# A change to a kernel

A Trainium2 kernel in raw Bass. Each change is traced through the code before it is run; then its result is given, and at the end why.

## The inputs

From the reference program:

~~~python
D_MODEL = 1024
BATCH = 1
SEQ = 256
DEPTH = 2
N_MIXERS = 2
HEAD_DIM = 64
N_HEADS = D_MODEL // HEAD_DIM
ATTN_WIDTH = N_HEADS * HEAD_DIM
ROPE_THETA = 10000.0
NORM_EPS = 1e-6
NSA_KV_HEADS = 2
NSA_GROUP = N_HEADS // NSA_KV_HEADS
NSA_KV_WIDTH = NSA_KV_HEADS * HEAD_DIM
NSA_BRANCHES = 3
CMP_LEN = 32
CMP_STRIDE = 16
CMP_HIDDEN = 256
SLC_LEN = 64
SLC_TOP = 16
WIN_LEN = 512
NSA_IN = ATTN_WIDTH + 6 * NSA_KV_WIDTH + ATTN_WIDTH + NSA_BRANCHES * N_HEADS
SLC_Q_BLOCK = 32
WIN_Q_BLOCK = 128
DIL_PATTERNS = ((128, 1), (512, 4), (2048, 16))
DIL_GROUP_HEADS = (N_HEADS - 2 * (N_HEADS // 3), N_HEADS // 3, N_HEADS // 3)
DIL_IN = 4 * ATTN_WIDTH
DIL_Q_BLOCK = 32
CHUNK = 64
Q_BLOCK = 128
NEG_INF = -1e30
LN_EPS = 1e-5
RMS_EPS = 1e-6
MLA_HEADS = 8
MLA_Q_RANK = 384
MLA_KV_RANK = 256
MLA_NOPE = 64
MLA_ROPE = 32
MLA_V = 64
SWA_HEADS = 8
SWA_KV_HEADS = 2
SWA_WINDOW = 128
SWA_LEFT_CHUNKS = SWA_WINDOW // CHUNK
FOX_HEADS = 8
CK_HEADS = 8
CK_LEFT_CHUNKS = 8
def setup_inputs(seed=0):
    out = dict(first_inputs(seed))
    for name, value in second_inputs(seed + 1).items():
        if name != "x":
            out[name + "_2"] = value
    return out
def setup_inputs(seed=0):
    import zlib
    import numpy as np
    out = dict(_drawn_inputs(seed))
    spreads = {}
    factors = {'norm_g': 4.83,
     'ada_b': 4.11,
     'nsa_pe_k': 8.0,
     'nsa_pe_v': 8.0,
     'nsa_ck_w1': 3.87,
     'nsa_ck_w2': 3.81,
     'ab_q_norm_2': 8.0,
     'ab_kv_norm_2': 8.0,
     'ab_sinks_2': 8.0,
     'cd_rel_bias_2': 7.991}
    for name, (base, spread) in spreads.items():
        noise = np.random.default_rng([zlib.crc32(name.encode()), seed]).standard_normal(out[name].shape)
        drawn = base * np.exp(spread * noise) if base else spread * noise
        out[name] = jnp.asarray(drawn.astype(out[name].dtype))
    for name, factor in factors.items():
        out[name] = (out[name] * factor).astype(out[name].dtype)
    return out
~~~

## The kernel

This version passes the check below. Parts that the changes do not touch are left out, as marked.

~~~python
from contextlib import ExitStack
import numpy as np
import concourse.bass as bass
from concourse import mybir
P = 128
D = 1024
T = 256
NT = T // P
KT = D // P
H = 16
DH = 64
HALF = DH // 2
SLOTS = 2
SLOT = 3072
ADA_W = 512
ADA_K = KT // 2
EARLY = (2, 3, 0, 1)
# ... lines 18 to 27 left out
FF_STEPS = 22
NCMP = 15
EPS_RMS = 1e-6
EPS_LN = 1e-5
ALPHA = 4.0 ** 0.25
SCALE = DH ** -0.5
MLA_SCALE = 96 ** -0.5
# ... lines 35 to 52 left out
class Tally:
# ... lines 54 to 58 left out
    def done(self, ins, sem=None):
        sem = self.own if sem is None else sem
        self.mark(ins, sem)
        self.eng.wait_ge(sem, self.n[sem.name] + (0 if self.turns is None else self.turns * self.per[sem.name]))
# ... lines 63 to 69 left out
class Signals:
    def __init__(self, ctx, nc, stage, names):
        self.s = {n: ctx.enter_context(nc.semaphore(f"{stage}_{n}")) for n in names.split()}
# ... lines 73 to 79 left out
def two_stacks(nc, a, out):
    with ExitStack() as ctx:
        def sem(name):
            return ctx.enter_context(nc.semaphore(name))
        def stage(name, names):
            return Signals(ctx, nc, name, names)
# ... lines 86 to 97 left out
        tok = sb("tok", [P, NT, D])
# ... lines 99 to 129 left out
        tmp = sb("tmp", [P, 2, 512])
# ... lines 131 to 134 left out
        bstat = sb("bstat", [P, NT, 4, 6])
        mv = sb("mv", [P, NT, 2])
        kr = sb("kr", [P, NT, 32])
        var = sb("var", [P, NT])
        rstd = sb("rstd", [P, NT])
# ... lines 140 to 149 left out
        lse = sb("lse", [P, 1, NT * H], over="tmp")
# ... lines 151 to 153 left out
        G = [ctx.enter_context(nc.psum_tensor(f"G{i}", [P, 512], F32)) for i in range(4)]
        S = [ctx.enter_context(nc.psum_tensor(f"S{i}", [P, 512], F32)) for i in range(2)]
        TB = [ctx.enter_context(nc.psum_tensor(f"T{i}", [P, 512], F32)) for i in range(2)]
        SB = [S, G[0:2]]
# ... lines 158 to 178 left out
        squares = glse[:, 7, 0:4]
# ... lines 180 to 185 left out
        flat = tmp[:].rearrange("p a b -> p (a b)")
        landed = [sem(f"slot{i}_landed") for i in range(SLOTS)]
        hi_done, lo_done = sem("hi_done"), sem("lo_done")
        used = sem("used")
        x_loaded, tab_loaded, small_loaded = sem("x_loaded"), sem("tab_loaded"), sem("small_loaded")
        ident_loaded = sem("ident_loaded")
        c_loaded, cb_zero, cb_ready, mod_zero = sem("c_loaded"), sem("cb_zero"), sem("cb_ready"), sem("mod_zero")
        mod0_loaded, mod1_loaded, swa_loaded, ck_loaded = (sem(n) for n in ("mod0_loaded", "mod1_loaded", "swa_loaded", "ck_loaded"))
        vec_loaded, vec_used = [sem("vec0_loaded"), sem("vec1_loaded")], sem("vec_used")
        consts_set, stored = sem("consts_set"), sem("stored")
        mod1_used, swa_used = sem("mod1_used"), sem("swa_used")
# ... lines 197 to 203 stand in the diff
        proj = {n: stage(n, "full taken") for n in ("nsa_in", "dil_in", "ab_in", "uq", "ukv", "cd_in")}
        outp = stage("outp", "full taken")
        ffn = [stage(f"ffn{i}", "gu_hi gu_lo dn_hi dn_lo gu_full gate_sum up_sum silu_done hidden high act_ready tile0 alpha_set") for i in range(2)]
        att = stage("att", "scores maxes probs turns turned pv outs")
        nsa_s = stage("nsa", "pos_turned pos_taken cmp_sub cmp_summed kc_ready blocks hidden hidden_act hid_turned hid_taken hid8 kv_full kcT_ready vbd scored cmp_exp cmp_prob cmp_turned cmp_taken cmp_out cmp_added added rot_ready keys_ready gates_exp v_ready")
        dil_s = stage("dil", "rot_ready lse_in lse_out v_ready share")
        ab_s = stage("ab", "c_ready nope rot_ready v_ready squared sink_in sink_exp")
        cd_s = stage("cd", "f_in f_exp f_ln f_ready cum aug_ready flipped bias_ready v_ready")
# ... lines 212 to 215 left out
        split0, part0 = {}, {}
        n_split = n_part = 0
        for name, count in (("nsa_in", NSA_C), ("w1", 2), ("late", 2 * LATE_NSA), ("nsa_out", OUT_C),
                            ("dil_in", DIL_C), ("late_gate", 2 * (LATE - LATE_NSA)), ("dil_out", OUT_C), ("ab_in", AB_C), ("uq", 1), ("ukv", 1),
                            ("ab_out", OUT_C), ("ffn0", FF_STEPS), ("cd_in", CD_C), ("cd_out", OUT_C), ("ffn1", FF_STEPS)):
            first[name] = n_items
            n_items += count
            if name not in ("w1", "late", "late_gate"):
                split0[name] = n_split
# ... lines 225 to 229 left out
        w1_early = [u[:, :, 1792:2816].rearrange("p t (k w) -> p t k w", k=4), tok[:].rearrange("p t (k w) -> p t k w", k=4)]
# ... lines 231 to 233 left out
        def out_high(item):
# ... lines 235 to 237 left out
            part = (whi[0], None, whi[1], out_hi3)[item]
            return [part[:, 0:half], part[:, half:2 * half]]
        def out_low(item):
            half = OUT_K * OUT_W // 2
            part = (wlo[0], out_lo1, wlo[1], out_lo3)[item]
            return [part[:, 0:half], part[:, half:2 * half]]
        def out_tile(parts, k):
            return parts[k // 2][:, (k % 2) * OUT_W:(k % 2 + 1) * OUT_W]
        OUT_BANK = ((0, 1), (3, 2))
# ... lines 247 to 286 left out
        def late_parts(pe, c, bank):
            for half in range(2):
# ... lines 289 to 293 left out
                ins.then_inc(late["part"], 1)
# ... lines 295 to 297 left out
        def late_sum(dve, c, bank):
            dve.wait_ge(late["part"], 2 * c + 2)
            dve.tensor_tensor(late_dst[c], late_dst[c], bank[:], ALU.add).then_inc(late["summed"], 1)
# ... lines 301 to 333 left out
        def turn_pe(pe, name, ready=None, tile=None, only=None):
# ... lines 335 to 369 left out
        def turn_low(dve, name, tile=None, only=None):
            groups, _, t0, _, _ = turns[name]
            for g, (srcs, takes) in of_tile(groups, tile) if only is None else ((only, groups[only]),):
# ... lines 373 to 375 left out
                dve.tensor_tensor(low, turn_src(name, g, takes[0]), dst.bitcast(F32), ALU.subtract).then_inc(turn["low"], 1)
        def rotate(tl, dst, src, c, s, n, half, t, scratch, ready=None):
# ... lines 378 to 443 left out
        def att_dve(dve, tl, name, bias_of, scale_of, take, sink=None, between=None, behind=None):
# ... lines 445 to 447 left out
            for p in range(n // 2 + 2):
                for i in (2 * p, 2 * p + 1):
                    if i < n:
# ... lines 451 to 453 left out
                        s, bank, bias, h = scr[:, i % 4, :], SB[p % 2][i % 2], bias_of(i), i % H
                        if i >= H:
                            dve.wait_ge(att["probs"], 2 * (b0 + i - H) + 2)
                        least, scale = 3e38, scale_of(i)
# ... lines 458 to 481 left out
        def att_act(act_, name, sink=lambda i: False, between=None, behind=None):
            n, b0 = len(att_jobs[name]), att_base[name]
            for p in range(n // 2 + 1):
                for i in (2 * p, 2 * p + 1):
                    if i < n:
                        act_.wait_ge(att["maxes"], 2 * (b0 + i) + 2)
                        h, s = i % H, scr[:, i % 4, :]
                        act_.activation(s[:, 1:1 + P], s[:, 1:1 + P], ACT.Exp, bias=negmax[:, h, 0:1], scale=-1.0).then_inc(att["probs"], 1)
                        act_.activation(s[:, 1 + P:1 + SW], s[:, 1 + P:1 + SW], ACT.Exp, bias=negmax[:, h, 1:2],
                                        scale=-1.0).then_inc(att["probs"], 1)
# ... lines 492 to 621 left out
        def _(pool):
# ... lines 623 to 632 left out
            def rstd_of(i):
                for t in range(NT):
                    pool.wait_ge(norm["var"], 2 * i + t + 1)
                    pool.tensor_tensor(rstd[:, t:t + 1], var[:, t:t + 1], mhalf[:, t:t + 1], ALU.pow).then_inc(norm["rstd"], 1)
            def pitch_v(lo, n, src, ready):
                vx = v_pitched(lo, n)
                for t in range(NT):
                    pool.tensor_copy(vx[:, t, :, 0:DH], u[:, t, src:src + n * DH].rearrange("p (n d) -> p n d", n=n)).then_inc(ready, 1)
                pool.memset(vx[:, :, :, DH], 1.0).then_inc(ready, 1)
# ... lines 642 to 657 left out
            pool.wait_ge(proj["nsa_in"]["taken"], 2 * -(-(NSA_Q + D) // NSA_W))
# ... lines 659 to 679 left out
            def split_item(name):
                n = first[name] + 1
                pool.wait_ge(landed[n % 2], 16 * (n // 2 + 1))
                pool.wait_ge(used, split0[name] - 1)
# ... lines 684 to 689 left out
            for dst, lo in ((tok, 0), (rotk, D)):
                pool.wait_ge(proj["dil_in"]["taken"], 2 * ((lo + D) // DIL_W))
                rotate_all(dst, lo, flat, dil_s["rot_ready"])
            pool.wait_ge(proj["dil_in"]["taken"], 2 * (3 * D // DIL_W))
# ... lines 694 to 701 left out
            pool.wait_ge(proj["ab_in"]["taken"], 2 * AB_C)
# ... lines 703 to 716 left out
            pool.wait_ge(proj["cd_in"]["taken"], 2 * CD_C)
# ... lines 718 to 730 left out
        def _(pe):
# ... lines 732 to 735 left out
            def gemm_chunk(name, st, m, j, w, n_k=KT, before_tile=None, between=None):
# ... lines 737 to 739 left out
                for t in range(NT):
# ... lines 741 to 749 left out
                    ins.then_inc(st["full"] if t == 0 else used, 1)
# ... lines 751 to 754 left out
            def gemm(name, st, count, w, before, turn_name, ready, banks_free=None, between=None, behind=None):
# ... lines 756 to 763 left out
                pe.wait_ge(*turned_tile(turn_name, 0))
# ... lines 765 to 780 left out
                pe.wait_ge(*turned_tile(turn_name, 1))
                for j in range(2):
                    chunk_part(j, 1, range(KT)).then_inc(used, 1)
# ... lines 784 to 795 left out
            def wide(name, st, k0, k_n, w, free):
# ... lines 797 to 799 left out
                for t in range(NT):
                    for half in range(2):
# ... lines 802 to 806 left out
                        ins.then_inc(st["full"] if (t, half) != (1, 1) else used, 1)
# ... lines 808 to 812 left out
            def ffn_pe(name, st):
# ... lines 814 to 824 left out
                def down(b, s, start, stop):
# ... lines 826 to 834 left out
                    ins.then_inc(used, 1)
# ... lines 836 to 845 left out
            def turn_half(i, first_, ready, value):
                pe.wait_ge(ready, value)
                for g in (first_, first_ + 1):
                    turn_pe(pe, f"o{i}", only=g)
            def project_out(i, name, half_ready, all_ready, next_turn, next_ready, early=True):
                l0 = turns[f"o{i}"][3]
                def item(n, t, low_):
                    half, late_half = n // 2, n % 2
                    bank = G[OUT_BANK[half][t]]
                    if name in APART and n == 1:
                        pe.wait_ge(item_low, APART.index(name) + 1)
# ... lines 857 to 869 left out
                item(0, 0, 1).then_inc(used, 1)
# ... lines 871 to 874 left out
                item(0, 1, 2).then_inc(used, 1)
# ... lines 876 to 880 left out
                pe.matmul(S[0][:, 0:P], ident, ident, start=True, stop=True).then_inc(used, 1)
                item(2, 1, 4).then_inc(used, 1)
                turn_pe(pe, next_turn, next_ready, 0)
                item(3, 1, 4).then_inc(outp["full"], 1)
            def norm_tiles(i, per_tile=2):
                def ready(g):
                    if i < 5:
                        if g % per_tile == 0:
                            pe.wait_ge(norm["ready"], norm_ready(i) - 1 + g // per_tile)
                    else:
                        pe.wait_ge(*((norm["ready"], norm_ready(i) - 1 + g // 2) if g % 2 else (norm["half"], norm_half(i) + 1 + g // 2)))
# ... lines 892 to 895 left out
            for b in range(len(EARLY)):
# ... lines 897 to 902 left out
                ins.then_inc(early["part"], 1)
# ... lines 904 to 944 left out
            pe.wait_ge(st["taken"], 2 * -(-(NSA_Q + D) // NSA_W))
# ... lines 946 to 1023 left out
            gemm("dil_in", proj["dil_in"], DIL_C, DIL_W, 0, "h1", norm_tiles(1), 4)
            pe.wait_ge(proj["dil_in"]["taken"], 2 * DIL_C)
# ... lines 1026 to 1048 left out
            gemm("ab_in", proj["ab_in"], AB_C, AB_W, 0, "x0", norm_tiles(2), 8, between=latents_turn)
# ... lines 1050 to 1100 left out
            gemm("cd_in", proj["cd_in"], CD_C, CD_W, 0, "x1", norm_tiles(6), behind=flip_behind)
            pe.wait_ge(cd_s["aug_ready"], 1)
            pe.wait_ge(proj["cd_in"]["taken"], 2 * CD_C)
# ... lines 1104 to 1116 left out
        def _(sc_e):
# ... lines 1118 to 1123 left out
            def high(name, q, j, cols):
                n0, k0 = first[name], split0[name]
                n = n0 + j
                sc_e.wait_ge(landed[n % 2], q * 16 + 16 * (n // 2 + 1))
                if not isinstance(q, int) or k0 + 2 * q + j >= 2:
                    sc_e.wait_ge(used, q * 2 + (k0 + j - 1))
                raw = ring[:, n % 2, 0:cols]
                if name in HALVED:
                    for half in range(2):
                        at = slice(half * cols // 2, (half + 1) * cols // 2)
                        sc_e.copy(whi[(k0 + j) % 2][:, at], raw[:, at]).then_inc(hi_done, 1)
                else:
                    sc_e.copy(whi[(k0 + j) % 2][:, 0:cols], raw).then_inc(hi_done, 1)
            def high_out(name, item):
                n = first[name] + item
                sc_e.wait_ge(landed[n % 2], 16 * (n // 2 + 1))
                if item == 0:
                    sc_e.wait_ge(used, split0[name] - 1)
                raw, parts = ring[:, n % 2, 0:OUT_K * OUT_W], out_high(item)
                if item == 1:
                    for half, part in enumerate(parts):
                        at = half * OUT_K * OUT_W // 2
                        ins = sc_e.copy(part, raw[:, at:at + OUT_K * OUT_W // 2])
# ... lines 1147 to 1149 left out
            def take_chunk(name, st, q, j, w, silu=False):
                at = q * (2 * w) + j * w
                for t in range(NT):
                    if t == 0:
                        sc_e.wait_ge(st["full"], q * 2 + j + 1)
                    else:
                        sc_e.wait_ge(used, q * 2 + (split0[name] + j + 1))
                    dst = u[:, t, at:at + w] if isinstance(at, int) else u[:, t, bass.ds(at, w)]
                    if silu:
                        sc_e.activation(dst, bank_of(name, j, t)[:, 0:w], ACT.Silu).then_inc(st["taken"], 1)
                    else:
                        sc_e.copy(dst, bank_of(name, j, t)[:, 0:w]).then_inc(st["taken"], 1)
            def project_in(name, turn_name, count, w, before_last=None, silu_from=None, behind=None):
                st = proj[name]
                high(name, 0, 0, KT * w)
                if name == "cd_in":
                    high(name, 0, 1, KT * w)
# ... lines 1167 to 1172 stand in the diff
                looped = min(silu_from, count - (2 if behind is not None else 0)) // 2 if count > 4 else 1
                if looped > 1:
                    with sc_e.Fori(1, looped) as q:
                        high(name, q, 0, KT * w)
                        take_chunk(name, st, q - 1, 1, w)
                        high(name, q, 1, KT * w)
                        take_chunk(name, st, q, 0, w)
                for q in range(looped, count // 2):
                    high(name, q, 0, KT * w)
                    take_chunk(name, st, q - 1, 1, w, 2 * q - 1 >= silu_from)
                    if behind is not None and q == count // 2 - 1:
                        behind()
                    high(name, q, 1, KT * w)
                    take_chunk(name, st, q, 0, w, 2 * q >= silu_from)
# ... lines 1187 to 1192 stand in the diff
                    turn_act(sc_e, f"o{i}", only=1)
                sc_e.wait_ge(att["scores"], att_base[att_last] + len(att_jobs[att_last]))
                high_out(name, 2)
# ... lines 1196 to 1201 stand in the diff
                        n = 2 * t + half
                        if n < 3:
                            sc_e.wait_ge(st["full"], n + 1)
                        else:
                            sc_e.wait_ge(used, split0[name] + 1)
                        sc_e.copy(u[:, t, at + half * w:at + (half + 1) * w], G[n][:, 0:w]).then_inc(st["taken"], 1)
                    if behind is not None:
                        behind(t)
            def ffn_act(name, turn_name, st):
                n0, k0 = first[name], split0[name]
                gu, dn = slice(0, 2 * KT * P), slice(2 * KT * P, 3 * KT * P)
                def high_gu(q, b, peeled=False):
                    sc_e.wait_ge(landed[b], q * 16 + 16 * (n0 // 2 + 1))
                    if peeled:
                        sc_e.wait_ge(used, k0 + b - 1)
# ... lines 1217 to 1219 left out
                def high_dn(q, b):
                    sc_e.wait_ge(used, q * 2 + (k0 + b - 1))
# ... lines 1222 to 1225 left out
                def high_act(q, b):
                    sc_e.wait_ge(st["hidden"], q * 2 + b + 1)
                    sc_e.copy(acth[:, b, :], act[:, b, :]).then_inc(st["high"], 1)
                high_gu(0, 0, True)
                turn_act(sc_e, turn_name, 0)
# ... lines 1231 to 1233 left out
                turn_act(sc_e, turn_name, 1)
                silu(0, 0)
                high_act(0, 0)
                with sc_e.Fori(1, FF_STEPS // 2) as q:
# ... lines 1238 to 1245 left out
                silu(FF_STEPS // 2 - 1, 1)
                high_act(FF_STEPS // 2 - 1, 1)
            def nsa_high(m):
                high("nsa_in", m // 2, m % 2, KT * NSA_W)
            def nsa_take(m):
# ... lines 1251 to 1254 left out
                for t in range(NT):
                    if t == 0:
                        sc_e.wait_ge(proj["nsa_in"]["full"], m + 1)
                    else:
                        sc_e.wait_ge(used, split0["nsa_in"] + m + 1)
# ... lines 1260 to 1300 left out
            sc_e.activation(gate[:], u[:, :, 2816:2864], ACT.Exp, scale=-1.0).then_inc(nsa_s["gates_exp"], 1)
# ... lines 1302 to 1330 left out
            for g in range(3):
                cols = slice(offs[g] * DH, offs[g + 1] * DH)
                ins = sc_e.activation(tok[:, 1, cols], tok[:, 1, cols], ACT.Copy, scale=share[:, 1, g:g + 1])
# ... lines 1334 to 1336 left out
            def latent_squares():
                sc_e.wait_ge(proj["ab_in"]["taken"], 4)
                for i, (lo, w) in enumerate(((0, 384), (384, 256))):
                    for t in range(NT):
                        sc_e.activation(tok[:, t, lo:lo + w], u[:, t, lo:lo + w], ACT.Square,
                                        accum_out=squares[:, 2 * i + t:2 * i + t + 1]).then_inc(ab_s["squared"], 1)
            def latents_taken():
                high("uq", 0, 0, 3 * 768)
                turn_act(sc_e, "ab_c")
            project_in("ab_in", "x0", AB_C, AB_W, latents_taken, behind=latent_squares)
            high("ukv", 0, 0, 2 * 1024)
# ... lines 1348 to 1367 left out
            ffn_act("ffn0", "f0", ffn[0])
            def forget_gate():
                sc_e.wait_ge(cd_s["f_in"], 1)
                sc_e.activation(fox[:, 1, :], fox[:, 1, :], ACT.Exp, scale=-1.0).then_inc(cd_s["f_exp"], 1)
                sc_e.wait_ge(cd_s["f_exp"], 1)
                sc_e.activation(fox[:, 1, :], fox[:, 1, :], ACT.Ln, bias=1.0).then_inc(cd_s["f_ln"], 1)
            project_in("cd_in", "x1", CD_C, CD_W, behind=forget_gate)
            high_out("cd_out", 0)
            turn_act(sc_e, "cd_rot")
# ... lines 1377 to 1382 stand in the diff
            done = tl.done
            TT, STT, TS = dve.tensor_tensor, dve.scalar_tensor_tensor, dve.tensor_scalar
            def note(signal):
                done(dve.tensor_copy(scm[:, 0:1], mv[:, 0, 0:1]), signal)
            def low(name, q, j, cols):
                n, k = first[name] + j, split0[name] + j
                raw = ring[:, n % 2, 0:cols]
                if name in HALVED:
                    for half in range(2):
                        at = slice(half * cols // 2, (half + 1) * cols // 2)
                        dve.wait_ge(hi_done, q * 4 + (part0[name] + 2 * j + half + 1))
                        TT(wlo[k % 2][:, at], raw[:, at], whi[k % 2][:, at].bitcast(F32), ALU.subtract).then_inc(lo_done, 1)
                    return
                dve.wait_ge(hi_done, q * 2 + (part0[name] + j + 1))
                TT(wlo[k % 2][:, 0:cols], raw, whi[k % 2][:, 0:cols].bitcast(F32), ALU.subtract).then_inc(lo_done, 1)
            def moments(src, t, pieces, layer_norm, eps):
                for c, piece in enumerate(src):
                    done(dve.bn_stats(bstat[:, t, c, :], piece))
                done(dve.bn_aggr(mv[:, t, :], bstat[:, t, 0:pieces, :]))
                v, mean = var[:, t:t + 1], mv[:, t, 0:1]
                if layer_norm:
                    done(TS(v, mv[:, t, 1:2], eps, None, ALU.add), norm["var"])
                else:
                    done(STT(v, mean, mean, mv[:, t, 1:2], ALU.mult, ALU.add))
                    done(TS(v, v, eps, None, ALU.add), norm["var"])
            vec_n = [0]
            def next_vec():
                v = vec_n[0]
                vec_n[0] += 1
                dve.wait_ge(vec_loaded[v % 2], 16 * (v // 2 + 1))
                return vec[:, v % 2, :]
# ... lines 1414 to 1421 stand in the diff
                for half, sig in enumerate((norm["half"], norm["ready"])):
                    cols = slice(half * 512, (half + 1) * 512)
                    done(STT(x[:, t, cols], x[:, t, cols], rstd[:, t:t + 1], b[:, cols], ALU.mult, ALU.add), sig)
            def layer_norm(i, g, b, pieces, t):
                moments([], t, pieces, True, EPS_LN)
                done(STT(x[:, t, :], x[:, t, :], mv[:, t, 0:1], g, ALU.subtract, ALU.mult))
                dve.wait_ge(norm["rstd"], 2 * i + t + 1)
                scale_halves(i, b, t)
            def set_pair(p, o, summed, r):
                done(dve.reciprocal(r.unsqueeze(3), summed))
                dst = tok[:, :, 2 * p * DH:(2 * p + 2) * DH].rearrange("p t (j d) -> p j t d", j=2)
                done(TT(dst, o, over(r, 3, DH), ALU.mult), att["outs"])
            def low_quarters(name, item, quarters):
                n, w = first[name] + item, OUT_K * OUT_W // 4
                dve.wait_ge(hi_done, part0[name] + item + 1)
                for quarter in quarters:
                    at, within = quarter * w, (quarter % 2) * w
                    ins = TT(out_low(item)[quarter // 2][:, within:within + w], ring[:, n % 2, at:at + w],
                             out_high(item)[quarter // 2][:, within:within + w].bitcast(F32), ALU.subtract)
                if quarters[-1] == 3:
                    ins.then_inc(lo_done, 1)
            def set_gated(p, o, summed, r):
                set_pair(p, o, summed, r)
                cols = slice(2 * p * DH, (2 * p + 2) * DH)
                done(TT(tok[:, :, cols], tok[:, :, cols], u[:, :, 3 * D + 2 * p * DH:3 * D + (2 * p + 2) * DH], ALU.mult))
            def low_out(name, item):
# ... lines 1448 to 1450 left out
                if item == 1:
                    for half in range(2):
                        at = half * OUT_K * OUT_W // 2
                        ins = TT(lo[half], raw[:, at:at + OUT_K * OUT_W // 2], hi[half].bitcast(F32), ALU.subtract)
                else:
                    hi, lo = ((whi[0], None, whi[1], out_hi3)[item], (wlo[0], None, wlo[1], out_lo3)[item])
                    ins = TT(lo[:, 0:OUT_K * OUT_W], raw, hi[:, 0:OUT_K * OUT_W].bitcast(F32), ALU.subtract)
                ins.then_inc(lo_done, 1)
            def project_out(i, name, gatev, between, finish, turn_name, early=True, low_first=2):
# ... lines 1460 to 1469 left out
                if gatev is None:
                    done(TS(alpha_ident, ident, ALPHA, None, ALU.mult), ffn[i - 2]["alpha_set"])
                low_out(name, 3)
                def evict(n, t, half):
                    dve.wait_ge(outp["full"], 4 * i + n + 1)
                    cols = slice(half * OUT_W, (half + 1) * OUT_W)
                    y, part = G[OUT_BANK[half][t]][:], x[:, t, cols]
                    if gatev is None:
# ... lines 1478 to 1485 stand in the diff
                evict(2, 1, 0)
                between()
                turn_low(dve, turn_name, 0)
                evict(3, 1, 1)
                finish(1)
            gu, dn = slice(0, 2 * KT * P), slice(2 * KT * P, 3 * KT * P)
            def low_ffn(st, q, b, part, what):
                dve.wait_ge(st[what + "_hi"], q * 2 + b + 1)
                TT(wlo[b][:, part], ring[:, b, part], whi[b][:, part].bitcast(F32), ALU.subtract).then_inc(st[what + "_lo"], 1)
            def ffn_dve(i, name, turn_name):
                st = ffn[i]
                turn_low(dve, turn_name, 1)
# ... lines 1498 to 1500 left out
                def hidden(q, b):
                    dve.wait_ge(st["gu_full"], q * 4 + 2 * b + 1)
                    dve.tensor_reduce(gsum[:, b, :], S[b][:].rearrange("p (h t) -> p t h", h=2), AX.X, ALU.add).then_inc(st["gate_sum"], 1)
                    dve.wait_ge(st["gu_full"], q * 4 + 2 * b + 2)
                    dve.tensor_reduce(act[:, b, :], TB[b][:].rearrange("p (h t) -> p t h", h=2), AX.X, ALU.add).then_inc(st["up_sum"], 1)
                    dve.wait_ge(st["up_sum"], q * 2 + b + 1)
                    dve.wait_ge(st["silu_done"], q * 2 + b + 1)
                    TT(act[:, b, :], act[:, b, :], sil[:, b, :], ALU.mult).then_inc(st["hidden"], 1)
                    dve.wait_ge(st["high"], q * 2 + b + 1)
                    TT(actl[:, b, :], act[:, b, :], acth[:, b, :].bitcast(F32), ALU.subtract).then_inc(st["act_ready"], 1)
                hidden(0, 0)
                with dve.Fori(1, FF_STEPS // 2) as q:
                    low_ffn(st, q, 0, gu, "gu")
                    hidden(q - 1, 1)
                    low_ffn(st, q, 0, dn, "dn")
                    low_ffn(st, q, 1, gu, "gu")
                    hidden(q, 0)
# ... lines 1518 to 1532 stand in the diff
                        lows(0)
                        turn_low(dve, turn_name, 0)
                        lows(1)
            def weave_out(name, i, out_name):
                def behind(p):
                    if p < 2:
                        weave_draw(dve, name, 2 * p)
                        weave_draw(dve, name, 2 * p + 1)
                    if p == 8:
# ... lines 1542 to 1544 left out
            def attention(name, bias_of, take, scale=lambda i: SCALE, sink=None, between=None, behind=None):
                att_dve(dve, tl, name, bias_of, scale, take, sink, between, behind)
            dve.wait_ge(x_loaded, 16)
            for t in range(NT):
                moments([x[:, t, c * 512:(c + 1) * 512] for c in range(2)], t, 2, False, EPS_RMS)
            gain0 = next_vec()
            dve.wait_ge(mod0_loaded, 16)
            def early_sum(b):
                dve.wait_ge(early["part"], b + 1)
                part = mod0[:, EARLY[b] * ADA_W:(EARLY[b] + 1) * ADA_W]
                TT(part, part, S[b % 2][:], ALU.add).then_inc(early["summed"], 1)
                dve.wait_ge(early["full"], b + 1)
                return part
            for b in range(2):
                part, cols = early_sum(b), slice(b * ADA_W, (b + 1) * ADA_W)
                done(STT(part, G[b][:], 1.0, gain0[:, cols], ALU.add, ALU.mult), vec_used if b == 1 else None)
                for t in range(NT):
                    if b == 0:
                        dve.wait_ge(norm["rstd"], t + 1)
                    done(STT(tok[:, t, cols], x[:, t, cols], rstd[:, t:t + 1], part, ALU.mult, ALU.mult))
# ... lines 1565 to 1567 left out
            for b in range(2, 4):
                early_sum(b)
                cols = slice((b - 2) * ADA_W, (b - 1) * ADA_W)
                for t in range(NT):
                    done(TT(tok[:, t, cols], tok[:, t, cols], G[b][:], ALU.add), early["taken"])
# ... lines 1573 to 1631 left out
            def compressed_max():
                dve.wait_ge(nsa_s["scored"], 1)
                for t in range(NT):
                    part = slice(t * H * NCMP, (t + 1) * H * NCMP)
# ... lines 1636 to 1647 left out
            def compressed_out(e):
# ... lines 1649 to 1652 left out
                done(TT(tmp[:, 0, :].rearrange("p (h d) -> p h d", h=8), G[3][:].rearrange("p (h d) -> p h d", h=8),
                        over(gates[:, t, g * 8:(g + 1) * 8, 0], 2, DH), ALU.mult), nsa_s["cmp_summed"])
            def take_gated(p, o, summed, r):
                branch, q = 1 + p // (H // 2), p % (H // 2)
                done(dve.reciprocal(r.unsqueeze(3), summed))
                done(TT(r, r, gates[:, :, 2 * q:2 * q + 2, branch].rearrange("p t j -> p j t"), ALU.mult))
                if branch == 1:
                    dst = tok[:, :, 2 * q * DH:(2 * q + 2) * DH].rearrange("p t (j d) -> p j t d", j=2)
                    done(TT(dst, o, over(r, 3, DH), ALU.mult), att["outs"])
                else:
                    if q >= 2:
                        dve.wait_ge(nsa_s["added"], q - 1)
                    done(TT(branch_out(q), o, over(r, 3, DH), ALU.mult), att["outs"])
            def gate_heads(lo, hi, sig):
                cols = slice(lo * DH, hi * DH)
                done(TT(tok[:, :, cols], tok[:, :, cols], u[:, :, 1792 + lo * DH:1792 + hi * DH], ALU.mult), sig)
            def late_steps(i):
                if i % 2 == 1 and i // 2 in LATE_AT:
                    late_sum(dve, LATE_AT.index(i // 2), G[3])
# ... lines 1672 to 1674 left out
            def woven(p):
# ... lines 1676 to 1678 left out
                elif p == 1:
                    compressed_max()
                elif p == 3:
                    compressed_prob()
                elif p in OUT_AT:
                    compressed_out(OUT_AT.index(p))
                elif p == 14:
# ... lines 1686 to 1689 left out
                elif p == 15:
                    low_out("nsa_out", 0)
                elif p == H:
                    dve.wait_ge(nsa_s["added"], 6)
                    gate_heads(8, 12, None)
                    turn_low(dve, "o0", only=0)
                    turn_low(dve, "o0", only=1)
            dve.wait_ge(mod1_loaded, 16)
            attention("nsa", lambda i: table("causal"), take_gated, between=late_steps, behind=woven)
# ... lines 1699 to 1705 stand in the diff
            project_out(0, "nsa_out", mod0[:, 2 * D:3 * D], lambda: low("dil_in", 0, 0, KT * DIL_W), norm_1, "h1", low_first=1)
            turn_low(dve, "h1", 1)
            with dve.Fori(1, DIL_C // 2) as i:
                for j in range(2):
                    low("dil_in", i, j, KT * DIL_W)
# ... lines 1711 to 1714 left out
            def group_weights(i):
                if i % 2 == 1 and i // 2 in LATE_DIL:
                    late_sum(dve, LATE_NSA + LATE_DIL.index(i // 2), G[3])
                if i == H + 1:
                    dve.wait_ge(att["probs"], 2 * (att_base["dil"] + H))
                    done(dve.tensor_reduce(top, negmax[:].rearrange("p h t -> p t h"), AX.X, ALU.min))
                    done(TT(lse[:, 0, :].rearrange("p (h t) -> p h t", t=NT), over(top, 1, H), negmax[:], ALU.subtract), dil_s["lse_in"])
            def dil_steps(p):
# ... lines 1723 to 1725 left out
                elif p == 8:
                    low_quarters("dil_out", 0, (0, 1))
            dve.wait_ge(proj["dil_in"]["taken"], 2 * DIL_C)
# ... lines 1729 to 1733 left out
            done(TT(lse[:, 0, :].rearrange("p (h t) -> p h t", t=NT), lse[:, 0, :].rearrange("p (h t) -> p h t", t=NT), den[:], ALU.mult))
            by_head = lse[:, 0, :].rearrange("p (h t) -> p t h", t=NT)
            for g in range(3):
                done(dve.tensor_reduce(share[:, :, g], by_head[:, :, offs[g]:offs[g + 1]], AX.X, ALU.add))
            done(TT(share, share, per_head, ALU.mult))
            done(dve.tensor_reduce(top, share, AX.X, ALU.add))
            done(dve.reciprocal(top, top))
            done(STT(share, share, 3.0, over(top, 2, 3), ALU.mult, ALU.mult), dil_s["share"])
            for g in range(3):
                cols = slice(offs[g] * DH, offs[g + 1] * DH)
                done(TS(tok[:, 0, cols], tok[:, 0, cols], share[:, 0, g:g + 1], None, ALU.mult), out_ready if g > 0 else None)
# ... lines 1745 to 1753 stand in the diff
            note(mod1_used)
            note(vec_used)
            turn_low(dve, "x0", 1)
            low("ab_in", 1, 0, KT * AB_W)
            latents = ((0, 384, q_gain), (384, 256, kv_gain))
            for i, (lo, w, gain) in enumerate(latents):
                for t in range(NT):
                    n = 2 * i + t
                    dve.wait_ge(ab_s["squared"], n + 1)
                    if i > 0:
                        dve.wait_ge(norm["rstd"], 2 * 3 + t + 1)
                    done(TS(var[:, t:t + 1], squares[:, n:n + 1], 1.0 / w, EPS_RMS, ALU.mult, ALU.add), norm["var"])
                if i == 0:
                    low("ab_in", 1, 1, KT * AB_W)
                for t in range(NT):
                    dve.wait_ge(norm["rstd"], 2 * (3 + i) + t + 1)
                    ins = STT(tok[:, t, lo:lo + w], u[:, t, lo:lo + w], rstd[:, t:t + 1], gain, ALU.mult, ALU.mult)
# ... lines 1771 to 1777 left out
            dve.wait_ge(proj["ab_in"]["taken"], 2 * AB_C)
# ... lines 1779 to 1791 left out
            attention("ab", lambda i: table("chunk") if i < 8 else bias8[:, (i - 8) * SW:(i - 7) * SW], set_pair,
                      scale=lambda i: MLA_SCALE if i < 8 else SCALE, sink=lambda i: negsink[:, i - 8:i - 7] if i >= 8 else None, behind=weave_out("ab", 2, "ab_out"))
# ... lines 1794 to 1816 left out
            dve.wait_ge(proj["cd_in"]["taken"], 2 * 6)
# ... lines 1818 to 1863 left out
    for half, c, s, inv in ((HALF, "cos", "sin", f(10000.0) ** (-np.arange(HALF, dtype=f) / f(HALF))),
                            (16, "cos_m", "sin_m", f(10000.0) ** (-np.arange(0, 32, 2, dtype=f) / f(32)))):
# ... lines 1866 to 1916 left out
        "ffn0": ffn_steps(v["ffn_w_gate_2"][0], v["ffn_w_up_2"][0], v["ffn_w_down_2"][0]),
        "ffn1": ffn_steps(v["ffn_w_gate_2"][1], v["ffn_w_up_2"][1], v["ffn_w_down_2"][1]),
# ... lines 1919 to 1931 left out
~~~

## The check

Each version is built for the chip and then run in the instruction-level simulator with its race detector on. The run must end, and the outputs must be finite and agree with the reference within bounds. A version can fail by a data race, a semaphore race, a deadlock, NaN or inf, wrong values, a read of memory that it has not written, or a refusal by the build. The simulator fills memory that was never written with NaN and refuses most reads of bytes that still belong to an earlier tile.

## Change 1, to the kernel above

~~~diff
--- before.py
+++ after.py
@@ -197,7 +197,7 @@
         dve_step, act_step, pool_step = sem("dve_step"), sem("act_step"), sem("pool_step")
         early_landed = [sem(f"early{m}_landed") for m in range(2 * len(EARLY))]
         early, late = stage("ada_early", "part summed full taken"), stage("ada_late", "part summed full taken")
-        norm = stage("norm", "var rstd ready half")
+        norm = stage("norm", "var rstd ready half resid squared meaned mean")
         turn = stage("turn", "turned taken low drawn")
         woven = stage("woven", "turned taken")
         out_ready, shared_ready, item_low = sem("out_ready"), sem("shared_ready"), sem("item_low")
@@ -1167,6 +1167,10 @@
                 turn_act(sc_e, turn_name, 0)
                 if name != "cd_in":
                     high(name, 0, 1, KT * w)
+                if name in ("dil_in", "ab_in"):
+                    row_squares(("dil_in", "ab_in").index(name), 1)
+                elif name == "cd_in":
+                    row_moments(0, "ffn0")
                 turn_act(sc_e, turn_name, 1)
                 take_chunk(name, st, 0, 0, w)
                 silu_from = count if silu_from is None else silu_from
@@ -1187,6 +1191,20 @@
                 if before_last is not None:
                     before_last()
                 take_chunk(name, st, count // 2 - 1, 1, w, count - 1 >= silu_from)
+            def row_squares(i, t):
+                sc_e.wait_ge(norm["resid"], 4 * i + 2 * (t + 1))
+                sc_e.activation(u[:, 0, 2 * D:3 * D], x[:, t, :], ACT.Square, scale=1.0 / 32, accum_out=var[:, t:t + 1]).then_inc(norm["squared"], 1)
+            def row_moments(i, name):
+                sc_e.wait_ge(used, split0[name] + FF_STEPS)
+                for half in range(2):
+                    ins = sc_e.activation(tok[:, 1, half * 512:(half + 1) * 512], G[2 + half][:], ACT.Copy, scale=1.0 / D,
+                                          accum_out=squares[:, half:half + 1])
+                ins.then_inc(norm["meaned"], 1)
+                sc_e.wait_ge(norm["mean"], i + 1)
+                for half in range(2):
+                    ins = sc_e.activation(tok[:, 1, half * 512:(half + 1) * 512], G[2 + half][:], ACT.Square, scale=-1.0, bias=mv[:, 1, 0:1],
+                                          accum_out=squares[:, 2 + half:3 + half])
+                ins.then_inc(norm["squared"], 1)
             def project_out(i, name, att_last, early=True):
                 if not early:
                     turn_act(sc_e, f"o{i}", only=0)
@@ -1196,6 +1214,8 @@
                 turn_act(sc_e, f"o{i}", only=2)
                 turn_act(sc_e, f"o{i}", only=3)
                 high_out(name, 3)
+                if i < 2:
+                    row_squares(i, 0)
             def take_wide(name, st, at, w, behind=None):
                 for t in range(NT):
                     for half in range(2):
@@ -1377,6 +1397,7 @@
             att_act(sc_e, "cd", behind=weave_out(3, "cd_out"))
             project_out(3, "cd_out", "cd")
             ffn_act("ffn1", "f1", ffn[1])
+            row_moments(1, "ffn1")
         @block.vector
         def _(dve):
             tl = Tally(dve, dve_step)
@@ -1414,8 +1435,12 @@
             def scale_gain(mod):
                 scale, g = mod[:, D:2 * D], next_vec()
                 done(STT(scale, scale, 1.0, g, ALU.add, ALU.mult), vec_used)
+            def squared_var(i, t):
+                dve.wait_ge(norm["squared"], NT * i + t + 1)
+                done(TS(var[:, t:t + 1], var[:, t:t + 1], EPS_RMS, None, ALU.add), norm["var"])
             def ada_norm(i, mod, t):
                 done(TT(tok[:, t, :], x[:, t, :], mod[:, D:2 * D], ALU.mult))
+                squared_var(0, t)
                 dve.wait_ge(norm["rstd"], 2 * i + t + 1)
                 done(STT(tok[:, t, :], tok[:, t, :], rstd[:, t:t + 1], mod[:, 0:D], ALU.mult, ALU.add), norm["ready"])
             def scale_halves(i, b, t):
@@ -1478,8 +1503,9 @@
                         done(STT(part, part, ALPHA, y, ALU.mult, ALU.add), outp["taken"])
                     else:
                         done(TT(tmp[:, n % 2, :], y, gatev[:, cols], ALU.mult), outp["taken"])
-                        done(TT(part, part, tmp[:, n % 2, :], ALU.add))
-                    done(dve.bn_stats(bstat[:, t, half, :], part))
+                        done(TT(part, part, tmp[:, n % 2, :], ALU.add), norm["resid"])
+                    if gatev is None:
+                        done(dve.bn_stats(bstat[:, t, half, :], part))
                 evict(0, 0, 0)
                 evict(1, 0, 1)
                 finish(0)
@@ -1518,15 +1544,23 @@
                     low_ffn(st, q, 1, dn, "dn")
                 hidden(FF_STEPS // 2 - 1, 1)
             def ffn_out(i, name, n, g, b, turn_name=None, lows=None):
+                def center(t, half):
+                    cols = slice(half * 512, (half + 1) * 512)
+                    done(STT(x[:, t, cols], G[2 * t + half][:], mv[:, t, 0:1], g[:, cols], ALU.subtract, ALU.mult))
                 for t in range(NT):
                     if t == 0:
                         dve.wait_ge(ffn[i]["tile0"], 1)
+                        moments([G[half][:] for half in range(2)], 0, 2, True, EPS_LN)
+                        center(0, 0)
+                        center(0, 1)
+                        dve.wait_ge(norm["meaned"], i + 1)
+                        done(TT(mv[:, 1, 0:1], squares[:, 0:1], squares[:, 1:2], ALU.add), norm["mean"])
                     else:
-                        dve.wait_ge(used, split0[name] + FF_STEPS)
-                    moments([G[2 * t + half][:] for half in range(2)], t, 2, True, EPS_LN)
-                    for half in range(2):
-                        cols = slice(half * 512, (half + 1) * 512)
-                        done(STT(x[:, t, cols], G[2 * t + half][:], mv[:, t, 0:1], g[:, cols], ALU.subtract, ALU.mult))
+                        dve.wait_ge(norm["squared"], 2 * NT + i + 1)
+                        done(TT(mv[:, 1, 1:2], squares[:, 2:3], squares[:, 3:4], ALU.add))
+                        done(TS(var[:, 1:2], mv[:, 1, 1:2], 1.0 / D, EPS_LN, ALU.mult, ALU.add), norm["var"])
+                        center(1, 0)
+                        center(1, 1)
                     dve.wait_ge(norm["rstd"], 2 * n + t + 1)
                     scale_halves(n, b, t)
                     if t == 0 and turn_name is not None:
@@ -1699,7 +1733,6 @@
             dve.wait_ge(nsa_s["added"], H // 2)
             gate_heads(12, 16, out_ready)
             def norm_1(t):
-                moments([], t, 2, False, EPS_RMS)
                 if t == 1:
                     low("dil_in", 0, 1, KT * DIL_W)
                 ada_norm(1, mod1, t)
@@ -1745,9 +1778,9 @@
             low_quarters("dil_out", 0, (2, 3))
             g_final = next_vec()
             def norm_2(t):
-                moments([], t, 2, False, EPS_RMS)
                 if t == 1:
                     low("ab_in", 0, 1, KT * AB_W)
+                squared_var(1, t)
                 dve.wait_ge(norm["rstd"], 2 * 2 + t + 1)
                 done(STT(x[:, t, :], x[:, t, :], rstd[:, t:t + 1], g_final, ALU.mult, ALU.mult), norm["ready"])
             project_out(1, "dil_out", mod1[:, 2 * D:3 * D], lambda: low("ab_in", 0, 0, KT * AB_W), norm_2, "x0", early=False, low_first=1)
~~~

### Trace

1. The diff, in order.
 - `norm` gains `resid squared meaned mean`.
 - ACT `project_in`: after `turn_act(..., 0)`, `row_squares(i, 1)` for dil_in/ab_in and `row_moments(0, "ffn0")` for cd_in.
 - ACT definitions: `row_squares` reads `x[:, t]`, writes `u[:, 0, 2D:3D]` and `var[:, t]`. `row_moments` reads G[2], G[3], writes `tok[:, 1]` and `squares[:, 0:4]`, reads `mv[:, 1, 0]`.
 - ACT `project_out`: `row_squares(i, 0)` for i < 2. At the end of ACT: `row_moments(1, "ffn1")`.
 - DVE: `squared_var` added, called in `ada_norm`; `evict` increments `resid` and keeps `bn_stats` only for `gatev is None`.
 - DVE `ffn_out`: tile 0 keeps moments from G[0], G[1]; tile 1 uses sums from ACT. `norm_1`, `norm_2` lose `moments`.

2. `resid` counts. `evict` runs (0,t0), (1,t0), (2,t1), (3,t1), so each of i=0, 1 adds 4. `row_squares` waits `4 * i + 2 * (t + 1)`: 2, 4, 6, 8. Each equals the count after both halves of row tile t. These close.

3. `squared` counts. Four `row_squares` give 1..4, awaited as `NT * i + t + 1` = 1, 2 (norm_1) and 3, 4 (norm_2). The two `row_moments` give 5 and 6, awaited as `2 * NT + i + 1` = 5, 6. These agree, and each `norm["var"]` increment is retained once per tile, so the Pool waits `2 * i + t + 1` are preserved.

4. Values. Square with scale 1/32 summed over 1024 columns is the mean square, which is what `mean*mean + var` gave. In `row_moments`, Copy at 1/D over two halves sums to the mean; Square with scale -1 and bias mean gives (mean - y)^2, and `1.0 / D, EPS_LN` completes the variance. The Trainium skill's ScalarE page gives `func(scale * in + bias)` with an accumulator output and per-partition pointer bias, so the forms are legal. The arithmetic closes.

5. Is the scratch `u[:, 0, 2048:3072]` still live at i=0? The last printed gate read is `gate_heads(12, 16, out_ready)`, columns 2560:2816. It is on DVE and waited through `done` before `project_out(0)`, hence before `resid` reaches 2. At i=1 the dilated gate columns begin at 3D, outside the scratch. The second scratch write waits for `resid` 4, which DVE reaches only after `finish(0)` has waited for `squared` 1. Later `take_chunk` writes follow the PE projection, which needs both tiles' `norm["ready"]`, hence both squares. No conflict appears in printed lines; other users in omitted lines cannot be judged.

6. Is `var` rewritten while Pool reads it? Before i=0, DVE waited `norm["rstd"]` at 1 and 2; before i=1, `norm_1` waited 3 and 4. The writes to `var` by ACT come after later `resid` increments, so the earlier Pool reads are finished. `mv[:, 0, 0:1]`, read by `note`, still has its initial writer, the first `moments` calls. Closed.

7. Can the first projection stall? ACT order: `high_out(nsa_out, 3)`, `row_squares(0, 0)`, `high(dil_in, 0, 0)`, `turn_act(h1, 0)`, `high(dil_in, 0, 1)`, `row_squares(0, 1)`. DVE order: evict 0, evict 1, `finish(0)`, evict 2, `between()` with low(dil_in, 0, 0), turn_low tile 0, evict 3, `finish(1)`.
 `finish(0)` needs `squared` 1, which ACT gives after evict 1. PE turns h1 tile 0 after `ready`, and then `item(3, 1, 4)`. ACT serves that turn before it asks for `resid` 4. `norm_1(1)` first runs low(dil_in, 0, 1), whose high half ACT issued before `row_squares(0, 1)`; then it waits `squared` 2, available after evict 3. No cycle. The ab_in transition has the same order in `project_in`, and `norm_2` also places its low before `squared_var(1, 1)`. It closes likewise.

8. Transition ffn0 to cd_in. DVE in `ffn_out` tile 0, in order: wait `ffn[i]["tile0"]`, moments, `center(0, 0)`, `center(0, 1)`, then `dve.wait_ge(norm["meaned"], i + 1)` with i=0, then the `mean` increment, then wait `rstd`, then `scale_halves(n, b, 0)`. The tile 0 increments of `norm["half"]` and `norm["ready"]` come only from that last call, below the `meaned` wait.
 Who increments `meaned`? Only `row_moments`. For ffn0 its sole call is inside ACT `project_in("cd_in", "x1", ...)`, whose order is `high(0, 0)`, `high(0, 1)`, `turn_act(sc_e, "x1", 0)`, then `row_moments(0, "ffn0")`.

9. Does `turn_act("x1", 0)` need DVE's tile 0? It evacuates the PE turn of x1 tile 0. PE starts that under `norm_tiles(6)`, whose i ≥ 5 branch waits `norm["half"]` for even g and `norm["ready"]` for odd g, starting from tile 0's values. Those belong to norm 6, the norm that `ffn_out` produces for ffn0. Hence:
 - DVE is at `meaned` ≥ 1, with `scale_halves` for tile 0 behind it;
 - PE is at `norm["half"]` for x1 group 0, waiting for DVE;
 - ACT is in `turn_act("x1", 0)`, waiting for PE, with `row_moments(0)` behind it.
 The body of `turn_act` is omitted, but taking a turned tile means waiting for PE's turn, and the `turn` stage has `turned` for it. A queue cannot pass a blocked wait: the Trainium skill's TensorE page calls ACT and DVE strict FIFO. The cycle has three members and no other increment of `meaned` exists.

10. Could an earlier norm's counts let PE through? Norm 5, after `project_out(2)`, has its own `half` and `ready` increments, and the target for g=0 is one past `norm_half(6)`. If an earlier count satisfied it, x1 would be turned before ffn0's output existed, and the version before the change would be wrong. So the wait really depends on `scale_halves` of this `ffn_out`.

11. Remaining place: `row_moments(1, "ffn1")` follows `ffn_act` directly, with no turn before it. PE finishes ffn1 independently, ACT meets `used`, sums, increments `meaned` 2, and DVE answers with `mean` 2. That handshake alone is sound. ACT reads G[2], G[3] while DVE reads G[0], G[1], different banks, and DVE's tile 1 reads wait on `squared`, so no bank collision.

12. Weighing: the new arithmetic, counts and first two handovers hold. The stop at ffn0 to cd_in occurs on every schedule, since `meaned` sits ahead of the tile 0 release on DVE but behind the tile 0 take on ACT. The forecast is a deadlock there, with DVE, PE and ACT waiting on each other.

Verdict before the run: it deadlocks (chance of passing: 3 in 100).

### Result

The version deadlocked.

~~~text
DeadlockException: Deadlock detected!
simulate(): machine quiescent with 53 timeline(s) still parked — deadlock:
  core 0 I-3418: parked on SemWait { wait: SyncWait { sync_type: semaphore, id: 146, ant_name: Some("norm_half"), wait_mode: sem_ge_imm, wait_value: Some(3), wait_reg: None }, receive_overhead_ns: 29 }
  core 0 I-5293: parked on SemWait { wait: SyncWait { sync_type: semaphore, id: 151, ant_name: Some("turn_turned"), wait_mode: sem_ge_imm, wait_value: Some(57), wait_reg: None }, receive_overhead_ns: 8 }
[cut]
~~~

## Trying a fix

Steps 8 and 9 found it: `norm_half` waiting for 3 is PE at x1 tile 0, and `turn_turned` at 57 is likely ACT in `turn_act`; the rest is cut. Tile 0 must be released before `meaned` is awaited; moving DVE's handshake there keeps ACT's order.

~~~diff
--- before.py
+++ after.py
@@ -1554,7 +1554,7 @@
                         center(0, 0)
                         center(0, 1)
+                    else:
                         dve.wait_ge(norm["meaned"], i + 1)
                         done(TT(mv[:, 1, 0:1], squares[:, 0:1], squares[:, 1:2], ALU.add), norm["mean"])
-                    else:
                         dve.wait_ge(norm["squared"], 2 * NT + i + 1)
                         done(TT(mv[:, 1, 1:2], squares[:, 2:3], squares[:, 3:4], ALU.add))
~~~

DVE now reaches `scale_halves(n, b, 0)` without ACT, so PE can turn x1 tile 0, ACT can take it and then enter `row_moments`. Both high halves precede that take, so `lows(0)` and `lows(1)` are served. Counts and the order of `meaned`, `mean`, `squared` stay. The remaining risk is a fault hidden so far: another user of `squares` or `tok[:, 1]` in left-out lines. That risk is moderate. Chance of passing: 83 in 100.

The patched version passed the check.

The pass confirms that the hang is gone and that no second fault showed in the check; the patched version was not run on a chip. The patch cures the fault. It gives up taking tile 1's mean on DVE during tile 0's step, for ffn1 too. "Tile 0 must be released before `meaned`" is too strong: ACT could instead call `row_moments` before the tile 0 take (not run).

## Why change 1 failed

A queue cannot pass its own blocked wait, so a release must not stand behind a wait whose increment comes only after the partner has waited, directly or through other engines, for that release. The rule comes from the code, plus the strict FIFO of ACT and DVE that step 9 cites.

Before the change, DVE took both tiles' moments itself, and its tile 1 wait, on `used`, came after tile 0's release.

The skill's hang page names unsatisfiable semaphore waits, so a chip would hang too (not run).

The trace in hindsight. The forecast was right. Step 9 decided it, on step 8's listing of what stands below DVE's `meaned` wait.

Step 5 is loose: it rests on "the PE projection, which needs both tiles'" ready. `gemm` waits `turned_tile(turn_name, 0)` well before `turned_tile(turn_name, 1)`, and the t == 0 take waits only `st["full"]`, likely met by tile 0 alone. The first `take_chunk` writes outside the scratch; the takes that reach it come after `gemm` has waited `turned_tile(turn_name, 1)`, so for them the order that step 5 names holds.

Steps 9 and 10 used the omitted `turn_act` body and the omitted `norm_half`; the message's wait on the semaphore `norm_half` settles the second doubt, and the one on `turn_turned` fits the first. Step 11's handshake for ffn1 was not tested in its old place: the patched version moves it to tile 1's branch there as well.

To carry over. When a change adds a wait between in-order engines, list what the waiting queue holds behind it, and check that the increment it waits for does not stand behind a wait that needs one of those held-back releases, through a third engine if need be.
